# A change to a kernel

A Trainium2 kernel in raw Bass for eight cores. Each change is traced through the code before it is run; then its result is given, and at the end why.

## The inputs

From the reference program:

~~~python
D_MODEL = 1024
BATCH = 1
SEQ = 512
DEPTH = 2
ATT_HEADS = 8
ATT_KV_HEADS = 2
HEAD_DIM = 64
WINDOW = 128
ROT_DIM = HEAD_DIM // 4
ROPE_THETA = 500000.0
SGU_GROUPS = 8
SGU_GROUP_DIM = 64
CHUNK = 128
CONV_WIDTH = 3
CONV_DIM = D_MODEL
D_FF = 2816
PLE_DIM = 256
N_EVEN = (DEPTH + 1) // 2
N_ODD = DEPTH // 2
ALPHA = (2 * DEPTH) ** 0.25
BETA = (8 * DEPTH) ** -0.25
LN_EPS = 1e-5
Q_W = ATT_HEADS * HEAD_DIM
KV_W = ATT_KV_HEADS * HEAD_DIM
SGU_W = SGU_GROUPS * SGU_GROUP_DIM
AB_IN = Q_W + 2 * KV_W + 2 * SGU_W
AB_OUT = Q_W + SGU_W
kernel_name = "hybrid_gmlp_swa_shortconv_deepnorm"
_drawn_inputs = setup_inputs
def setup_inputs(seed: int = 0) -> dict:
    key = jax.random.key(seed)
    ks = jax.random.split(key, 24)
    nrm = jax.random.normal
    f32 = jnp.float32
    x = nrm(ks[0], (BATCH, SEQ, D_MODEL), f32)
    p = nrm(ks[1], (DEPTH, BATCH, SEQ, PLE_DIM), f32)
    offset = jax.random.randint(ks[2], (BATCH, 1), 0, 4096, dtype=jnp.int32)
    positions = offset + jnp.arange(SEQ, dtype=jnp.int32)[None, :]
    ln_g = 1.0 + 0.02 * nrm(ks[3], (DEPTH, 3, D_MODEL), f32)
    ln_b = 0.02 * nrm(ks[4], (DEPTH, 3, D_MODEL), f32)
    ffn_w_gate = nrm(ks[5], (DEPTH, 2, D_MODEL, D_FF), f32) * D_MODEL ** -0.5
    ffn_w_up = nrm(ks[6], (DEPTH, 2, D_MODEL, D_FF), f32) * D_MODEL ** -0.5
    ffn_w_down = nrm(ks[7], (DEPTH, 2, D_FF, D_MODEL), f32) * (D_FF ** -0.5 * BETA)
    ab_w_in = nrm(ks[8], (N_EVEN, D_MODEL, AB_IN), f32) * D_MODEL ** -0.5
    ab_sinks = nrm(ks[9], (N_EVEN, ATT_HEADS), f32)
    sgu_ln_g = 1.0 + 0.02 * nrm(ks[10], (N_EVEN, SGU_W), f32)
    sgu_ln_b = 0.02 * nrm(ks[11], (N_EVEN, SGU_W), f32)
    sgu_w_s = nrm(ks[12], (N_EVEN, SGU_GROUPS, CHUNK, CHUNK), f32) * CHUNK ** -0.5
    sgu_b_s = 1.0 + 0.1 * nrm(ks[13], (N_EVEN, SGU_GROUPS, CHUNK), f32)
    ab_w_out = nrm(ks[14], (N_EVEN, AB_OUT, D_MODEL), f32) * (AB_OUT ** -0.5 * BETA)
    sc_w_in = nrm(ks[15], (N_ODD, D_MODEL, 3 * CONV_DIM), f32) * D_MODEL ** -0.5
    sc_conv_w = nrm(ks[16], (N_ODD, CONV_WIDTH, CONV_DIM), f32) * CONV_WIDTH ** -0.5
    sc_w_out = nrm(ks[17], (N_ODD, CONV_DIM, D_MODEL), f32) * (CONV_DIM ** -0.5 * BETA)
    ple_w_proj = nrm(ks[18], (DEPTH, PLE_DIM, D_MODEL), f32) * PLE_DIM ** -0.5
    ple_w_gate = nrm(ks[19], (DEPTH, D_MODEL, D_MODEL), f32) * D_MODEL ** -0.5
    return {"x": x, "p": p, "positions": positions, "ln_g": ln_g, "ln_b": ln_b,
            "ffn_w_gate": ffn_w_gate, "ffn_w_up": ffn_w_up, "ffn_w_down": ffn_w_down,
            "ab_w_in": ab_w_in, "ab_sinks": ab_sinks, "sgu_ln_g": sgu_ln_g, "sgu_ln_b": sgu_ln_b,
            "sgu_w_s": sgu_w_s, "sgu_b_s": sgu_b_s, "ab_w_out": ab_w_out,
            "sc_w_in": sc_w_in, "sc_conv_w": sc_conv_w, "sc_w_out": sc_w_out,
            "ple_w_proj": ple_w_proj, "ple_w_gate": ple_w_gate}
def setup_inputs(seed=0):
    import zlib
    import numpy as np
    out = dict(_drawn_inputs(seed))
    spreads = {}
    factors = {'ab_sinks': 8.0, 'sgu_ln_g': 8.0, 'sgu_ln_b': 8.0, 'sgu_b_s': 3.789}
    for name, (base, spread) in spreads.items():
        noise = np.random.default_rng([zlib.crc32(name.encode()), seed]).standard_normal(out[name].shape)
        drawn = base * np.exp(spread * noise) if base else spread * noise
        out[name] = __import__('jax').numpy.asarray(drawn.astype(out[name].dtype))
    for name, factor in factors.items():
        out[name] = (out[name] * factor).astype(out[name].dtype)
    return out
~~~

## The kernel

This version passes the check below. Parts that the changes do not touch are left out, as marked.

~~~python
from contextlib import ExitStack
import concourse.bass as bass
import numpy as np
from concourse import mybir
F32 = mybir.dt.float32
F32R = mybir.dt.float32r
I32 = mybir.dt.int32
ALU = mybir.AluOpType
ACT = mybir.ActivationFunctionType
AX = mybir.AxisListType
P = 128
CORES = 8
SEQ = 512
OWN = SEQ // CORES
HALO = 2
MAIN = OWN + HALO
EARLY = 128
WIN = EARLY + MAIN
D = 1024
DT = D // P
HALF = 512
QUADS = 2
QUARTER = 256
PER = DT // QUADS
DEPTH = 2
D_FF = 2816
FT = D_FF // P
FJOBS = FT // 2
SLAB = 2048
RAW = 12
GROWN = 3
# ... lines 32 to 37 left out
GROUPS, GROUP_DIM = 8, 64
# ... lines 39 to 64 left out
    slot, after, load = [], [], []
# ... lines 66 to 83 left out
    return c1, c2, float(TWO_PI - c1 - c2)
def build_program(nc, weights, xT, pT, positions, ln_gb, sinks, sgu_gb, sgu_wT, sgu_b, conv_w,
                  consts, att_mask, sgu_mask, starts, outT):
# ... lines 87 to 93 stand in the diff
        return (PARTS[n] - 1) % RING
    ctx = ExitStack()
    with ctx:
        def sb(name, shape, dt=F32):
            return ctx.enter_context(nc.sbuf_tensor(name, shape, dt))
        def sem(name):
            return ctx.enter_context(nc.semaphore(name))
        w_hi = sb("w_hi", [P, RING, SLAB], F32R)
        w_lo, raw = [], []
        def padded(size):
            return (size + 31) // 32 * 32
        def add_slot(at):
            w_lo.append(nc.alloc_sbuf_tensor_at(f"w_lo{len(w_lo)}", [P, SLAB], F32R, offset=at))
            raw.append(nc.alloc_sbuf_tensor_at(f"raw{len(raw)}", [P, SLAB], F32, offset=at))
# ... lines 108 to 120 left out
        o_hi, o_lo = (nc.alloc_sbuf_tensor_at(f"o_{part}", [P, FT, MAIN], F32R, offset=at + i * main_size)
# ... lines 122 to 126 left out
        wide_low, wide = sb("wide_low", [P, 2, 2, WIN]), sb("wide", [P, 2, 2, WIN])
# ... lines 128 to 130 left out
        normed = {"E": nc.alloc_sbuf_tensor_at("normed_E", [P, D], F32, offset=normed_at), "M": sb("normed_M", [P, D])}
        low_rows = nc.alloc_sbuf_tensor_at("low_rows", [P, QUADS, HALF], F32R, offset=normed_at)
        stats6 = {g: sb(f"stats6_{g}", [P, 2, 6]) for g in "EM"}
        stats2 = {g: sb(f"stats2_{g}", [P, 2]) for g in "EM"}
        dev = {g: sb(f"dev_{g}", [P, 2]) for g in "EM"}
        shift = {g: sb(f"shift_{g}", [P, 1]) for g in "EM"}
# ... lines 137 to 148 left out
        spatial = {g: sb(f"spatial_{g}", [P, GROUPS, MAIN]) for g in "EM"}
        smask = {g: normed["E"][:, i * MAIN:(i + 1) * MAIN] for i, g in enumerate("EM")}
        sbias = sb("sbias", [P, GROUPS])
        ones = sb("ones", [P, 1])
        sgu_gain = sb("sgu_gain", [P, 2 * HALF])
# ... lines 154 to 159 left out
        kq = {"kE": normed["M"][:, 0:P], "kM": normed["M"][:, P:2 * P], "q": normed["M"][:, HALF:D]}
# ... lines 161 to 163 left out
        vz = {g: sb(f"vz_{g}", [P, KV, P]) for g in "EM"}
        probs = sb("probs", [P, KV, QT, WIN])
# ... lines 166 to 171 stand in the diff
        conv_c = probs[:, :, :, :].rearrange("p g j t -> p (g j t)")[:, 0:D]
        conv_cz, conv_b = sgu_gain, normed["M"]
        czT = sb("czT", [P, DT, HALO + MAIN])
        conv_y, conv_t = spatial["E"], spatial["M"]
        fold, whole = conv_c, conv_cz
        ple_s, ple_t = conv_c, conv_cz
        bank = [ctx.enter_context(nc.psum_tensor(f"bank{b}", [P, 512], F32)) for b in range(8)]
        loaded = [sem(f"loaded{s}") for s in range(RAW + GROWN)]
        hi_ready, lo_ready, slab_used = sem("hi_ready"), sem("lo_ready"), sem("slab_used")
# ... lines 181 to 186 left out
        ident_ready, spatial_ready = sem("ident_ready"), sem("spatial_ready")
# ... lines 188 to 190 left out
        xT_ready = {g: [sem(f"xT_ready_{g}{h}") for h in range(QUADS)] for g in "EM"}
        x_hi_ready = {g: [sem(f"x_hi_ready_{g}{h}") for h in range(QUADS)] for g in "EM"}
        x_lo_ready = {g: [sem(f"x_lo_ready_{g}{h}") for h in range(QUADS)] for g in "EM"}
# ... lines 194 to 202 left out
        var_ready = {g: sem(f"var_ready_{g}") for g in "EM"}
        std_ready = {g: sem(f"std_ready_{g}") for g in "EM"}
        shift_ready = {g: sem(f"shift_ready_{g}") for g in "EM"}
        normed_ready = {g: [sem(f"normed_ready_{g}{h}") for h in range(QUADS)] for g in "EM"}
        x_turned = {g: sem(f"x_turned_{g}") for g in "EM"}
# ... lines 208 to 214 left out
        probs_turned, probsT_E, probsT_M, pv_done = (sem(n) for n in ("probs_turned", "probsT_E", "probsT_M", "pv_done"))
        gelu_v, sgu_var, sgu_std, sgu_scale = (sem(n) for n in ("gelu_v", "sgu_var", "sgu_std", "sgu_scale"))
# ... lines 217 to 223 stand in the diff
        up_copied, up_whole = sem("up_copied"), sem("up_whole")
        gate_copied, gate_whole = sem("gate_copied"), sem("gate_whole")
        sig_ready, ple_ready, ple_turned = sem("sig_ready"), sem("ple_ready"), sem("ple_turned")
        TOK = {"E": EARLY, "M": MAIN, "O": OWN}
        AT = {"E": 0, "M": EARLY, "O": EARLY + HALO}
# ... lines 229 to 231 left out
        FIRST_DOWN_BANKS, DOWN_BANKS = {"E": (4, 5), "M": (6, 7)}, {"M": (1, 3), "O": (3, 5)}
        FIRST_X_BANKS, X_BANKS = {"E": (0, 0, 1), "M": (2, 1, 3)}, {"M": (7, 6, 2), "O": (7, 7, 2)}
# ... lines 234 to 240 stand in the diff
        PT_BANKS, PV_BANK, MIX_BANK, SGUT_BANK = {"E": (0, 2), "M": (4, 6)}, 0, 1, 2
        TILE_BANKS, BLOCKS = (0, 1), SLAB // P
        def last_slab_of(d):
            return FIRST["down", 0, 0] + (FT * (d + 1) - 1) // BLOCKS
# ... lines 245 to 250 left out
        def groups_of(layer, half):
            return "EM" if (layer, half) == (0, 0) else "M"
        def x_banks(layer, half):
            return FIRST_X_BANKS if (layer, half) == (0, 0) else X_BANKS
        def down_banks(layer, half):
# ... lines 256 to 262 stand in the diff
        def quad(buf, h, g):
            return buf[:, h * PER:(h + 1) * PER, AT[g]:AT[g] + TOK[g]]
        def high_cols(g):
            return slice(AT[g], AT[g] + TOK[g]) if g != "O" else slice(0, OWN)
# ... lines 267 to 270 left out
        def inner_quad(buf, h):
            return buf[:, h * PER:(h + 1) * PER, :]
        def main_parts(k, g):
            return o_hi[:, k, :], o_lo[:, k, :]
        def tiles(b, n, width, at=0):
            return bank[b][:, at:at + n * width].rearrange("p (k t) -> p k t", k=n)
# ... lines 277 to 288 left out
        def _(sp):
            sp.dma_start(x[:, :, :], xT).then_inc(x_loaded, 16)
            for n in range(2):
                sp.dma_start(raw[SLOT[n]][:, :], weights[n]).then_inc(loaded[SLOT[n]], 16)
            for n in range(2, N_SLABS):
                if n >= RAW:
                    sp.wait_ge(slab_used, SLOT_AFTER[n])
                sp.dma_start(raw[SLOT[n]][:, :], weights[n]).then_inc(loaded[SLOT[n]], 16)
# ... lines 297 to 311 left out
            sp.wait_ge(out_stored, 16 * QUADS)
        N_CONST, N_MIXER = 8, 6
        @block.gpsimd
        def _(pool):
# ... lines 316 to 321 left out
            nc.gpsimd.memset(ones[:, :], 1.0).then_inc(ones_ready, 1)
            pool.wait_ge(mixer_loaded, 16 * N_MIXER)
            for g in "EM":
                n = TOK[g]
                nc.gpsimd.tensor_tensor(spatial[g][0:n, :, :], spatial[g][0:n, :, :],
                                        smask[g][0:n, :].unsqueeze(1).broadcast_to([n, GROUPS, MAIN]),
                                        ALU.mult).then_inc(spatial_ready, 1)
        @block.scalar
        def _(act):
            done, warmed = [0], [0]
            def split_to(last):
                for n in range(done[0], min(last + 1, N_SLABS)):
                    done[0] = n + 1
                    if n in DIRECT:
                        continue
                    act.wait_ge(loaded[SLOT[n]], 16 * SLOT_LOAD[n])
                    if PARTS[n] > RING:
                        act.wait_ge(slab_used, SPLIT[PARTS[n] - 1 - RING] + 1)
                    nc.scalar.activation(w_hi[:, ring(n), :], raw[SLOT[n]][:, :], ACT.Copy).then_inc(hi_ready, 1)
# ... lines 341 to 346 left out
            for h in range(QUADS):
                k = slice(h * PER, (h + 1) * PER)
                nc.scalar.activation(x_hi[:, k, :], x[:, k, :], ACT.Copy).then_inc(first_hi, 1)
            act.wait_ge(loaded[0], 16)
            for h in range(QUADS):
                for i in (2 * h, 2 * h + 1):
                    c = slice(i * PIECE, (i + 1) * PIECE)
                    nc.scalar.activation(w_hi[:, 0, c], raw[0][:, c],
                                         ACT.Copy).then_inc(head_hi if i < HEAD - 1 else hi_ready, 1)
            act.wait_ge(loaded[1], 16)
            for half, signal in enumerate((second_hi, hi_ready)):
                c = slice(half * SLAB // 2, (half + 1) * SLAB // 2)
                nc.scalar.activation(w_hi[:, 1, c], raw[1][:, c], ACT.Copy).then_inc(signal, 1)
            done[0] = 2
            def setup():
                act.wait_ge(const_loaded, 16 * N_CONST)
                act.wait_ge(setup_ready, 5)
                nc.scalar.activation(ident_r[:, :], ident, ACT.Copy).then_inc(ident_ready, 1)
                nc.scalar.activation(p_hi[:, :], p_raw[:, :], ACT.Copy).then_inc(p_hi_ready, 1)
# ... lines 366 to 372 left out
            def first_ffn():
                def inner_high(f):
                    act.wait_ge(wide_ready, f + 1)
                    nc.scalar.activation(first_o_hi[:, f, :], wide[:, f % 2, 0, :], ACT.Copy).then_inc(wide_hi, 1)
                split_to(2)
                for f in range(FT):
# ... lines 379 to 382 left out
                    for i, (done_signal, b) in enumerate(zip((gate_done, slab_used), WIDE_BANKS[f % 2])):
# ... lines 384 to 386 left out
                        nc.scalar.activation(wide_low[:, f % 2, i, :], bank[b][:, WIN:2 * WIN],
                                             ACT.Copy).then_inc(wide_copied, 1)
# ... lines 389 to 394 left out
                for d in range(DT):
# ... lines 396 to 399 left out
                    nc.scalar.activation(wide_low[:, d % 2, 0, :], bank[TILE_BANKS[d % 2]][:, WIN:2 * WIN],
                                         ACT.Copy).then_inc(tile_copied, 1)
                warm(ACT.Sqrt)
            def ffn(layer, half):
                n0, count = FIRST["up", layer, half], FJOBS * (2 * layer + half - 1)
                def inner_high(j):
                    act.wait_ge(inner_turned, count + j + 1)
                    dst, _, src = inner_places(layer, half, j)
                    nc.scalar.activation(dst, src, ACT.Copy).then_inc(inner_hi, 1)
                for j in range(FJOBS):
                    last = n0 + 2 * j + 1
                    split_to(last + 2)
                    act.wait_ge(slab_used, last + 1)
# ... lines 413 to 422 left out
            def packed_ffn(layer, half):
                n0, count = FIRST["up", layer, half], FJOBS * (2 * layer + half - 1)
                def copy_low(j):
                    act.wait_ge(slab_used, n0 + 2 * j + 2)
                    nc.scalar.activation(low_rows[:, 0, :], bank[PACKED_UP_BANK[j % 3]][:, :], ACT.Copy).then_inc(up_copied, 1)
# ... lines 428 to 433 left out
                def inner_high(j):
                    act.wait_ge(inner_turned, count + j + 1)
                    dst, _, src = inner_places(layer, half, j)
                    nc.scalar.activation(dst, src, ACT.Copy).then_inc(inner_hi, 1)
# ... lines 438 to 450 left out
            def deviation(g, i):
                act.wait_ge(var_ready[g], i + 1)
                nc.scalar.activation(dev[g][0:TOK[g], 0:1], stats2[g][0:TOK[g], 1:2], ACT.Sqrt,
                                     bias=eps[0:TOK[g], 1:2]).then_inc(std_ready[g], 1)
# ... lines 455 to 459 left out
            def refresh(g, i, h, r, banks):
                act.wait_ge(x_turned[g], h + 1 if g == "E" else 3 * i + 3)
# ... lines 462 to 467 left out
                nc.scalar.activation(x_high(slice(h * PER, (h + 1) * PER), g), quad(x, h, g), ACT.Copy).then_inc(x_hi_ready[g][h], 1)
            def norm(layer, which, last, banks, next_func):
# ... lines 470 to 472 left out
                if g == "O":
                    for h, (signal, count) in enumerate(((half_summed, i + 1), (slab_used, last + 1))):
                        act.wait_ge(signal, count)
                        nc.scalar.activation(fold[0:OWN, h * HALF:(h + 1) * HALF], bank[banks[g][h]][OWN:2 * OWN, :],
                                             ACT.Copy).then_inc(low_copied, 1)
# ... lines 478 to 485 left out
                if (layer, which) == (0, 0):
                    split_to(last + 3)
                    deviation("E", i)
                    act.wait_ge(spatial_ready, 2)
# ... lines 490 to 494 left out
            def attention_mixer():
                kv, sv_first, su_rest, out = (FIRST[n, 0] for n in ("kv", "sv", "su_rest", "mix_out"))
                act.wait_ge(setup_ready, 5)
                for i, g in enumerate("ME"):
                    split_to(sv_first + i)
                    act.wait_ge(*((main_kv_done, 1) if g == "M" else (slab_used, kv + 1)))
                    for head in range(KV):
                        c = slice(head * HEAD_DIM, (head + 1) * HEAD_DIM)
                        nc.scalar.activation(vz[g][0:TOK[g], head, c], bank[KV_BANKS[g]][0:TOK[g], P + c.start:P + c.stop],
                                             ACT.Copy).then_inc(vz_ready, 1)
                split_to(su_rest)
                act.wait_ge(q_turned, 1)
                nc.scalar.activation(qT[:, :, :], tiles(QT_BANK, QT, MAIN), ACT.Copy).then_inc(qT_ready, 1)
                act.wait_ge(k_turned, 1)
                act.wait_ge(kz_cleared, 1)
                for head in range(KV):
                    rows = slice(head * HEAD_DIM, (head + 1) * HEAD_DIM)
                    nc.scalar.activation(kz[rows, head, :], bank[KT_BANK][rows, 0:WIN], ACT.Copy).then_inc(kz_ready, 1)
# ... lines 513 to 524 left out
                act.wait_ge(slab_used, su_rest)
# ... lines 526 to 528 left out
                act.wait_ge(slab_used, su_rest + 1)
                nc.scalar.activation(su[0:MAIN, :], bank[SU_BANK][0:MAIN, :], ACT.Gelu_apprx_tanh).then_inc(gelu_u, 1)
                for g in range(KV):
                    act.wait_ge(probs_turned, g + 1)
                    nc.scalar.activation(probsT["E"][:, g, :], bank[PT_BANKS["E"][g]][:, 0:QT * MAIN],
                                         ACT.Copy).then_inc(probsT_E, 1)
                warm(ACT.Sqrt)
                for i, g in enumerate("EM"):
                    n = TOK[g]
# ... lines 538 to 540 left out
                def scale_v(i, g):
                    n = TOK[g]
                    act.wait_ge(sgu_scale, i + 1)
                    nc.scalar.activation(sv[g][0:n, :], sv[g][0:n, :], ACT.Identity, scale=dev[g][0:n, 1:2],
                                         bias=shift[g][0:n, :]).then_inc(v_scaled, 1)
# ... lines 546 to 552 stand in the diff
                split_to(out + 3)
            def conv_mixer():
                n0, out = FIRST["conv_in", 1], FIRST["mix_out", 1]
                def copy_out(dst, h, b, last, signal):
                    act.wait_ge(slab_used, last + 1)
                    nc.scalar.activation(dst[0:MAIN, h * HALF:(h + 1) * HALF], bank[b][0:MAIN, :],
                                         ACT.Copy).then_inc(signal, 1)
                def turned_product(h):
                    act.wait_ge(cz_turned, h + 1)
                    nc.scalar.activation(czT[:, h * PER:(h + 1) * PER, HALO:HALO + MAIN], tiles((7, 2)[h], PER, MAIN),
                                         ACT.Copy).then_inc(czT_ready, 1)
                def high(h):
                    act.wait_ge(conv_ready, h + 1)
                    k = slice(h * PER, (h + 1) * PER)
                    nc.scalar.activation(pack_hi[:, k, :], conv_y[:, k, HALO:MAIN], ACT.Copy).then_inc(conv_hi, 1)
# ... lines 568 to 582 left out
            def embedding(layer):
                n0, n, packed = FIRST["ple_gate", layer], TOK[PLE_GROUP[layer]], PLE_GROUP[layer] == "O"
                for h in range(QUADS):
                    split_to(n0 + 2 * h + 3)
                    act.wait_ge(slab_used, n0 + 2 * h + 2)
                    if packed:
                        nc.scalar.activation(low_rows[:, h, :], bank[GATE_BANKS[h]][:, :], ACT.Copy).then_inc(gate_copied, 1)
# ... lines 590 to 605 left out
        def _(dve):
            done, chain = [0], [0]
            def link(ins):
                chain[0] += 1
                ins.then_inc(dve_chain, 1)
                dve.wait_ge(dve_chain, chain[0])
            def split_to(last):
                for n in range(done[0], min(last + 1, N_SLABS)):
                    done[0] = n + 1
                    if n in DIRECT:
                        continue
                    dve.wait_ge(hi_ready, PARTS[n])
                    s = ring(n)
                    nc.vector.tensor_tensor(w_lo[SLOT[n]][:, :], raw[SLOT[n]][:, :], w_hi[:, s, :].bitcast(F32),
                                            ALU.subtract).then_inc(lo_ready, 1)
            def low(dst, whole, high, signal):
                nc.vector.tensor_tensor(dst, whole, high.bitcast(F32), ALU.subtract).then_inc(signal, 1)
# ... lines 623 to 653 left out
            def reduce_by(parts):
                for part, c in parts:
                    link(nc.vector.scalar_tensor_tensor(out=a, in0=part, scalar=-c, in1=a, op0=ALU.mult, op1=ALU.add))
            def coarse_angles():
                link(nc.vector.tensor_tensor(lo, t, hi, ALU.subtract))
# ... lines 659 to 661 left out
            def table_angles():
                pi = float(np.float32(3.1415925))
                link(nc.vector.tensor_scalar(a, a, pi, -pi, ALU.min, ALU.max))
                link(nc.vector.scalar_tensor_tensor(out=t, in0=a, scalar=-1.0, in1=a, op0=ALU.mult, op1=ALU.max))
                nc.vector.tensor_scalar(t, t, -1.0, float(np.pi / 2), ALU.mult, ALU.add).then_inc(angle_ready, 1)
            def parameter_parts():
                link(nc.vector.tensor_scalar(nsink[:, :], nsink[:, :], -1.0, None, ALU.mult))
                dve.wait_ge(p_hi_ready, 1)
                low(p_lo[:, :], p_raw[:, :], p_hi[:, :], p_lo_ready)
            def gate_rest():
# ... lines 672 to 678 stand in the diff
            def first_ffn():
                def inner_low(f):
                    dve.wait_ge(wide_hi, f + 1)
                    low(first_o_lo[:, f, :], wide[:, f % 2, 0, :], first_o_hi[:, f, :], wide_lo)
                preparations = (angles, whole_turns, coarse_angles, reduced_angles, table_angles, parameter_parts)
                for f in range(FT):
                    if f >= 2:
                        dve.wait_ge(wide_lo, f - 1)
                    for i, b in enumerate(WIDE_BANKS[f % 2]):
                        dve.wait_ge(wide_copied, 2 * f + i + 1)
                        nc.vector.tensor_tensor(wide[:, f % 2, i, :], bank[b][:, 0:WIN], wide_low[:, f % 2, i, :],
                                                ALU.add).then_inc(wide_summed, 1)
# ... lines 691 to 698 stand in the diff
                    dve.wait_ge(wide_silu, f + 1)
                    nc.vector.scalar_tensor_tensor(out=wide[:, f % 2, 0, :], in0=wide[:, f % 2, 0, :], scalar=FFN_SCALE,
# ... lines 701 to 703 left out
                for d in range(DT):
# ... lines 705 to 708 left out
                    nc.vector.tensor_tensor(wide[:, d % 2, 0, :], bank[TILE_BANKS[d % 2]][:, 0:WIN], wide_low[:, d % 2, 0, :],
                                            ALU.add).then_inc(tile_whole, 1)
            def ffn(layer, half):
                n0, count = FIRST["up", layer, half], FJOBS * (2 * layer + half - 1)
                def inner_low(j):
                    dve.wait_ge(inner_hi, count + j + 1)
                    high, dst, src = inner_places(layer, half, j)
                    low(dst, src, high, inner_lo)
# ... lines 717 to 767 left out
                nc.vector.tensor_copy(quad(x_hi, h, "M"), quad(x, h, "M")).then_inc(x_hi_ready["M"][h], steps)
                dve.wait_ge(x_hi_ready["M"][h], steps * r)
                nc.vector.tensor_tensor(quad(x_lo, h, "M"), quad(x, h, "M"), quad(x_hi, h, "M").bitcast(F32),
                                        ALU.subtract).then_inc(x_lo_ready["M"][h], steps)
            def sum_statistics(g, banks, h):
                return statistics(g, [(h, sums(g, banks, h))])
            def norm(layer, which, last, banks):
# ... lines 775 to 778 left out
                def whole_sums(h):
                    if g == "O":
                        dve.wait_ge(low_copied, QUADS * PACKED.index((layer, which)) + h + 1)
# ... lines 782 to 785 left out
                    else:
                        dve.wait_ge(*((main_summed, 1) if first else (slab_used, last + 1)))
# ... lines 788 to 808 left out
                if g == "O":
                    normalise(0, HALF).then_inc(normed_ready[g][0], 2)
# ... lines 811 to 832 left out
                low(x_low(k, g), quad(x, 1, g), x_high(k, g), x_lo_ready[g][1])
                if first:
                    dve.wait_ge(early_summed, 1)
                    sum_statistics("E", banks, 0)
                    link(sum_statistics("E", banks, 1))
                    aggregate("E", QUADS, var_ready["E"])
                    dve.wait_ge(std_ready["E"], 1)
                    scale_and_shift("E", shift_ready["E"])
                    split_to(last + 4)
# ... lines 842 to 847 stand in the diff
                s, d = (t.rearrange("p (h e) -> p h e", h=heads) for t in (src, dst))
                c, sn = (t[0:n, "EM".index(g), :].unsqueeze(1).broadcast_to([n, heads, ROT]) for t in (cos, sin))
                t = rot_tmp[0:n, 0:heads, :]
# ... lines 851 to 853 left out
                link(nc.vector.tensor_tensor(d[:, :, 0:ROT], s[:, :, 0:ROT], c, ALU.mult))
                ins = nc.vector.tensor_tensor(d[:, :, 0:ROT], d[:, :, 0:ROT], t, ALU.add)
                ins.then_inc(signal, 1)
            def attention_mixer():
                q, sv_first, su_rest, out = (FIRST[n, 0] for n in ("q", "sv", "su_rest", "mix_out"))
                dve.wait_ge(table_ready, 4)
                dve.wait_ge(slab_used, q + 2)
                rotate(kq["q"][0:MAIN, :], bank[Q_BANK][0:MAIN, :], "M", HEADS, q_rotated)
                split_to(FIRST["kv", 0])
# ... lines 863 to 872 left out
                def mask_and_max(b):
                    h, pair = slice(2 * KV * b, 2 * KV * (b + 1)), probs[0:m, :, 2 * b:2 * b + 2, :]
                    for j in (2 * b, 2 * b + 1):
                        dve.wait_ge(scores_done, j + 1)
                        ins = nc.vector.scalar_tensor_tensor(
# ... lines 878 to 889 left out
                link(nc.vector.tensor_tensor(sm[0:m, 4, :], sm[0:m, 2, :], sm[0:m, 3, :], ALU.add))
                link(nc.vector.reciprocal(sm[0:m, 4, :], sm[0:m, 4, :]))
                link(nc.vector.tensor_scalar(sm[0:m, 4, :], sm[0:m, 4, :], MIX_SCALE, None, ALU.mult))
                for g in range(KV):
                    scale = sm[0:m, 4, :].rearrange("p (j g) -> p j g", g=KV)[:, :, g:g + 1]
                    nc.vector.tensor_tensor(probs[0:m, g, :, :], probs[0:m, g, :, :],
                                            scale.broadcast_to([m, QT, WIN]), ALU.mult).then_inc(probs_ready, 1)
                dve.wait_ge(gelu_v, 1)
                link(statistics("E", [(0, sv["E"][:, :])]))
                aggregate("E", 1, sgu_var)
                for g in range(KV):
                    dve.wait_ge(probs_turned, g + 1)
                    nc.vector.tensor_copy(probsT["M"][0:m, g, :],
                                          bank[PT_BANKS["M"][g]][0:m, 0:QT * MAIN]).then_inc(probsT_M, 1)
                dve.wait_ge(gelu_v, 2)
                link(statistics("M", [(0, sv["M"][0:m, :])]))
                aggregate("M", 1, sgu_var)
# ... lines 907 to 920 stand in the diff
                split_to(out + 2)
                dve.wait_ge(sguT_hi, 1)
                low(inner_quad(o_lo, 1), tiles(SGUT_BANK, PER, MAIN), inner_quad(o_hi, 1), sguT_lo)
                split_to(out + 3)
            def conv_mixer():
                n0, out, m = FIRST["conv_in", 1], FIRST["mix_out", 1], MAIN
                def gated(h):
                    c = slice(h * HALF, (h + 1) * HALF)
                    dve.wait_ge(c_ready, h + 1)
                    dve.wait_ge(slab_used, n0 + 4 * h + 4)
# ... lines 931 to 965 left out
            def embedding(layer):
                n0, r, g = FIRST["ple_gate", layer], X_OF["ple", layer], PLE_GROUP[layer]
                n = TOK[g]
                for h in range(QUADS):
                    c = slice(h * HALF, (h + 1) * HALF)
                    split_to(n0 + 3 + (h if g == "O" else 2 * h))
                    dve.wait_ge(sig_ready, QUADS * layer + h + 1)
                    nc.vector.tensor_tensor(ple_t[0:n, c], ple_s[0:n, c], bank[PLE_BANKS[layer][h]][0:n, :],
                                            ALU.mult).then_inc(ple_ready, 1)
                    dve.wait_ge(ple_turned, QUADS * layer + h + 1)
# ... lines 976 to 988 left out
        def _(pe):
# ... lines 990 to 993 left out
            def direct_slab(n, b, refresh, late):
                pe.wait_ge(loaded[SLOT[n]], 16 * SLOT_LOAD[n])
                for k in range(PER):
                    pe.wait_ge(xT_ready["M"][0], 4 * refresh - 3 + k)
                    last = nc.tensor.matmul(bank[b][0:MAIN, :], cols(x, k, "M"), raw[SLOT[n]][:, k * HALF:(k + 1) * HALF],
                                            start=k == 0, stop=False)
# ... lines 1000 to 1020 left out
            def x_job(n, banks, refresh=None, between=None, late=(None, None)):
                for s in range(QUADS):
# ... lines 1023 to 1026 left out
                    last.then_inc(slab_used, 1)
# ... lines 1028 to 1035 left out
            def out_slab(n, d, slabs, banks, groups, parts, done=slab_used, start=True):
                pe.wait_ge(lo_ready, PARTS[n])
                def product(kk, h, g):
                    k, c = 2 * d + kk, slice(kk * D + h * HALF, kk * D + (h + 1) * HALF)
                    return three_passes(bank[banks[g][h]][0:TOK[g], :], *parts(k, g), n, c,
                                        start and k == 0, k == 2 * slabs - 1)
                if d < slabs - 1 or "M" not in groups:
                    for kk in range(2):
                        for g in groups:
                            for h in range(QUADS):
                                last = product(kk, h, g)
                else:
                    for h in range(QUADS):
                        for kk in range(2):
                            last = product(kk, h, "M")
                        if h == 0:
                            last.then_inc(half_summed, 1)
                if done is not None:
                    last.then_inc(done, 1)
# ... lines 1055 to 1064 left out
            def packed_x_slab(n, s, b, refresh=None):
# ... lines 1066 to 1076 left out
                last.then_inc(slab_used, 1)
# ... lines 1078 to 1085 left out
            def packed_slab(n, d, slabs, banks):
                pe.wait_ge(lo_ready, PARTS[n])
                for h in range(QUADS):
                    for kk in range(2):
                        k, c = 2 * d + kk, slice(kk * D + h * HALF, kk * D + (h + 1) * HALF)
# ... lines 1091 to 1093 left out
                last.then_inc(slab_used, 1)
            def turn(out, src, n, width=P):
                return nc.tensor.transpose(out, src, ident[0:n, 0:n])
            def down(layer, half, ready, between):
                n0, banks = FIRST["down", layer, half], DOWN_BANKS
                for d in range(FT // 2):
                    ready(d)
                    out_slab(n0 + d, d, FT // 2, banks, "M", main_parts)
                    if d == 0:
# ... lines 1103 to 1108 stand in the diff
                    pe.wait_ge(tile_whole, d + 1)
                    h, c = d // PER, slice((d % PER) * P, (d % PER + 1) * P)
                    for g, signal in (("M", half_summed if d == PER - 1 else main_summed), ("E", early_summed)):
                        last = nc.tensor.transpose(bank[FIRST_DOWN_BANKS[g][h]][0:TOK[g], c],
                                                   wide[:, d % 2, 0, AT[g]:AT[g] + TOK[g]], ident)
                        if d == DT - 1 or (d == PER - 1 and g == "M"):
                            last.then_inc(signal, 1)
                        elif g == "E":
# ... lines 1117 to 1119 left out
                for b in range(DT * FT):
# ... lines 1121 to 1134 left out
                    last = nc.tensor.matmul(out[:, 0:WIN], w_lo[SLOT[n]][:, c], first_o_hi[:, k, :], start=False, stop=k == FT - 1)
                    if k == FT - 1:
                        last.then_inc(tile_done, 1)
                        if b % BLOCKS == BLOCKS - 1:
                            pe.wait_ge(tile_done, d + 1)
                            pe.sem_inc(slab_used, 1)
                    elif b % BLOCKS == BLOCKS - 1:
# ... lines 1142 to 1160 stand in the diff
                    nc.tensor.matmul(bank[IDLE_BANK][:, 0:WIN], kz[:, 0, 0:P], kz[:, 1, :], start=True, stop=True)
                for f in range(FT):
                    if f > 1:
# ... lines 1164 to 1166 left out
                    for i, b in enumerate(WIDE_BANKS[f % 2]):
                        for k in range(DT):
# ... lines 1169 to 1178 left out
                            c = slice((2 * k + i) * P, (2 * k + i + 1) * P)
                            nc.tensor.matmul(bank[b][:, 0:2 * WIN], w_hi[:, f % RING, c],
                                             x_parts[:, k, :, :].rearrange("p s t -> p (s t)"), start=(k == 0), stop=False)
# ... lines 1182 to 1189 stand in the diff
                def turn_inner(j):
                    pe.wait_ge(inner_ready, count + j + 1)
                    if j >= 1:
                        pe.wait_ge(inner_lo, count + j)
                    for kk in range(2):
                        last = turn(bank[TURN_BANK][:, kk * MAIN:(kk + 1) * MAIN],
                                    inner[0:MAIN, j % 2, kk * P:(kk + 1) * P], MAIN)
# ... lines 1197 to 1204 left out
            def packed_ffn(layer, half, refresh):
                n0, down0, count = FIRST["up", layer, half], FIRST["down", layer, half], FJOBS * (2 * layer + half - 1)
# ... lines 1207 to 1235 left out
            def keep_warm(products, b=IDLE_BANK):
                for _ in range(products):
                    nc.tensor.matmul(bank[b][:, 0:DEPTH * PLE_T * MAIN], ident_r[:, :], p_hi[:, :], start=True, stop=True)
            def turn_x(g, i, banks, between=None):
                n = TOK[g]
                for p in range(PER):
                    h = p // 2
                    pe.wait_ge(normed_ready[g][h], 1 if g == "E" else 2 * i + 1 + p if h == 0 else i + 1)
# ... lines 1244 to 1249 left out
            def norm(layer, which, between=None):
                pe.wait_ge(p_hi_ready, 1)
                keep_warm(BEFORE_TURN[layer, which])
                if (layer, which) in PACKED:
                    turn_x("O", 3 * layer + which, X_BANKS)
                    keep_warm(AFTER_TURN)
                else:
                    turn_x("M", 3 * layer + which, X_BANKS, between or (lambda: keep_warm(BETWEEN_TURNS)))
            def attention_mixer():
                q, su_first, kv, sv_first, su_rest, out = (FIRST[n, 0] for n in ("q", "su", "kv", "sv", "su_rest", "mix_out"))
                m, r = MAIN, X_OF[0, 0]
                x_job(q, {"M": Q_BANK}, r)
                turn_x("E", 0, FIRST_X_BANKS)
                x_slab(su_first, 0, {"M": SU_BANK}, "M").then_inc(slab_used, 1)
                x_slab(kv, 0, KV_BANKS, "M", 2 * P).then_inc(main_kv_done, 1)
                x_slab(kv, 0, KV_BANKS, "E", 2 * P, r).then_inc(slab_used, 1)
                x_slab(sv_first, 0, SV_BANKS, "E")
                pe.wait_ge(q_rotated, 1)
                for j in range(QT):
                    last = turn(bank[QT_BANK][:, j * m:(j + 1) * m], kq["q"][0:m, j * P:(j + 1) * P], m)
                last.then_inc(q_turned, 1)
# ... lines 1271 to 1276 stand in the diff
                for j in range(QT):
                    for g in range(KV):
# ... lines 1279 to 1281 left out
                for g in "EM":
                    last = x_slab(sv_first + 1, 1, SV_BANKS, g)
                last.then_inc(slab_used, 1)
                x_slab(su_rest, 1, {"M": SU_BANK}, "M").then_inc(slab_used, 1)
                for g in range(KV):
                    pe.wait_ge(probs_ready, g + 1)
                    for j in range(QT):
                        c = slice(j * m, (j + 1) * m)
                        turn(bank[PT_BANKS["E"][g]][:, c], probs[0:m, g, j, 0:EARLY], m)
                        last = turn(bank[PT_BANKS["M"][g]][0:m, c], probs[0:m, g, j, EARLY:WIN], m)
                    last.then_inc(probs_turned, 1)
                banks = {"M": OUT_BANKS[0]}
# ... lines 1294 to 1297 left out
                for g in range(KV):
                    for grp in "EM":
                        n = TOK[grp]
                        last = nc.tensor.matmul(bank[PV_BANK][:, 0:QT * m], vz[grp][0:n, g, :], probsT[grp][0:n, g, :],
                                                start=(g == 0 and grp == "E"), stop=(g == KV - 1 and grp == "M"))
                last.then_inc(pv_done, 1)
                for i, g in enumerate("EM"):
                    n = TOK[g]
                    pe.wait_ge(v_scaled, i + 1)
                    for grp in range(GROUPS):
                        c = slice(grp * GROUP_DIM, (grp + 1) * GROUP_DIM)
                        last = nc.tensor.matmul(bank[MIX_BANK][0:m, c], spatial[g][0:n, grp, :], sv[g][0:n, c],
                                                start=(g == "E" and grp == 0), stop=(g == "M" and grp == GROUPS - 1))
                last.then_inc(mixed_done, 1)
                pe.wait_ge(attT_lo, 1)
                out_slab(out, 0, 4, banks, "M", main_parts, start=False)
                pe.wait_ge(sgu_ready, 1)
# ... lines 1315 to 1321 stand in the diff
            def conv_mixer():
                n0, out, m = FIRST["conv_in", 1], FIRST["mix_out", 1], MAIN
                def turn_cz(h):
# ... lines 1325 to 1349 left out
            def embedding_products(layer, parts):
# ... lines 1351 to 1357 left out
                if (PLE_T - 1, QUADS - 1) in parts:
                    last.then_inc(slab_used, 1)
            def embedding(layer):
                n0, g = FIRST["ple_gate", layer], PLE_GROUP[layer]
                m = TOK[g]
                def turn_added(h):
                    pe.wait_ge(ple_ready, QUADS * layer + h + 1)
# ... lines 1365 to 1501 left out
~~~

## The check

Each version is built for the chip and then run in the instruction-level simulator with its race detector on. The run must end, and the outputs must be finite and agree with the reference within bounds. A version can fail by a data race, a semaphore race, a deadlock, NaN or inf, wrong values, a read of memory that it has not written, or a refusal by the build. The simulator fills memory that was never written with NaN and refuses most reads of bytes that still belong to an earlier tile. The race detector takes semaphore waits and drains, with what follows from them, as order. Queue order serves between TensorE's matmuls and transposes, except in the row-tile case below; on another engine it does not order a compute instruction's write after an earlier compute instruction's read, whatever the distance. It also counts as data races, when nothing orders them, two engines on one PSUM bank and 32-partition quadrant, reads included; two matmuls from different row tiles of one tiling mode into one bank and quadrant; and two Pool instructions in which different Q7 cores both read or both write the same 16 partitions, the cores being counted from each operand's start partition. A wait on an engine's compute instruction covers its earlier compute instructions. Most reads of SBUF or PSUM bytes last written under another tensor's name are refused, padding included.

## Change 1, to the kernel above

~~~diff
--- before.py
+++ after.py
@@ -87,7 +87,8 @@
     FIRST, N_SLABS = plan_slabs()
     GROWN_AT = FIRST["down", 0, 0] + FT // 2
     SLOT, SLOT_AFTER, SLOT_LOAD = plan_slots(N_SLABS, GROWN_AT)
-    DIRECT = {FIRST["q", 0], FIRST["up", 0, 1], FIRST["ple_gate", 0], FIRST["up", 1, 0], FIRST["conv_in", 1]}
+    DIRECT = {FIRST["q", 0], FIRST["up", 0, 1], FIRST["ple_gate", 0], FIRST["up", 1, 0], FIRST["conv_in", 1],
+              FIRST["mix_out", 0] + 1}
     SPLIT = [n for n in range(N_SLABS) if n not in DIRECT]
     PARTS = [sum(m <= n for m in SPLIT) for n in range(N_SLABS)]
     def ring(n):
@@ -166,6 +167,7 @@
         probsT = {g: t[:, :, :, :].rearrange("p a b t -> p (a b t)")[:, 0:KV * QT * MAIN].rearrange("p (g t) -> p g t", g=KV)
                   for g, t in zip("EM", (wide_low, wide))}
         sm = sb("sm", [P, 5, HEADS])
+        att_whole = wide_low[:, :, :, :].rearrange("p a b t -> p (a b t)")[:, 0:2 * MAIN].rearrange("p (j t) -> p j t", j=2)
         sv = {g: normed["E"][:, i * HALF:(i + 1) * HALF] for i, g in enumerate("EM")}
         gain, rest = sgu_gain[:, 0:HALF], sgu_gain[:, HALF:2 * HALF]
         su, mixed = (normed["M"][:, i * HALF:(i + 1) * HALF] for i in range(2))
@@ -217,7 +219,8 @@
         v_scaled, gelu_u = sem("v_scaled"), sem("gelu_u")
         ones_ready, rows_summed, rest_ready = sem("ones_ready"), sem("rows_summed"), sem("rest_ready")
         mixed_done, sgu_ready, sgu_turned = sem("mixed_done"), sem("sgu_ready"), sem("sgu_turned")
-        sguT_hi, sguT_lo, attT_hi, attT_lo = (sem(n) for n in ("sguT_hi", "sguT_lo", "attT_hi", "attT_lo"))
+        sguT_hi, sguT_lo, attT_hi, attT_lo, att_ready = (sem(n) for n in ("sguT_hi", "sguT_lo", "attT_hi", "attT_lo",
+                                                                           "att_ready"))
         c_ready, cz_ready, cz_turned, czT_ready = (sem(n) for n in ("c_ready", "cz_ready", "cz_turned", "czT_ready"))
         b_ready, b_turned, conv_ready, conv_hi, conv_lo = (sem(n) for n in ("b_ready", "b_turned", "conv_ready",
                                                                            "conv_hi", "conv_lo"))
@@ -234,7 +237,7 @@
         ADDED_BANKS = (7, 2)
         OUT_BANKS = ((3, 5), (3, 4))
         PLE_BANKS, GATE_BANKS = ((4, 5), (4, 1)), (0, 6)
-        ROWS_BANK, ROWS_AT = 4, 16
+        ROWS_BANK, ROWS_AT = 3, HALF - GROUPS
         PLE_GROUP = ("M", "O")
         Q_BANK, SU_BANK, KV_BANKS, SV_BANKS = 6, 7, {"E": 4, "M": 2}, {"E": 5, "M": 3}
         KT_BANK, QT_BANK, SCORE_BANK = 1, 0, (0, 2, 4, 6)
@@ -256,7 +259,7 @@
             return FIRST_DOWN_BANKS if (layer, half) == (0, 0) else DOWN_BANKS
         IDLE_BANK, BETWEEN_TURNS, AFTER_TURN, WARM_START = 0, 3, 14, 26
         BEFORE_TURN = {(0, 1): 19, (0, 2): 1, (1, 0): 19, (1, 1): 38, (1, 2): 20}
-        FIRST_BEFORE_TURN, FIRST_IDLE_BANK = 20, 0
+        FIRST_BEFORE_TURN, FIRST_IDLE_BANK = 3, 0
         PIECE = SLAB // HEAD
         def cols(buf, k, g):
             return buf[:, k, AT[g]:AT[g] + TOK[g]]
@@ -546,7 +549,8 @@
                 scale_v(0, "E")
                 scale_v(1, "M")
                 act.wait_ge(pv_done, 1)
-                nc.scalar.activation(inner_quad(o_hi, 0), tiles(PV_BANK, PER, MAIN), ACT.Copy).then_inc(attT_hi, 1)
+                nc.scalar.activation(o_hi[:, 0:2, :], tiles(PV_BANK, 2, MAIN), ACT.Copy).then_inc(attT_hi, 1)
+                nc.scalar.activation(att_whole, tiles(PV_BANK, 2, MAIN, 2 * MAIN), ACT.Copy).then_inc(att_ready, 1)
                 split_to(out + 2)
                 act.wait_ge(sgu_turned, 1)
                 nc.scalar.activation(inner_quad(o_hi, 1), tiles(SGUT_BANK, PER, MAIN), ACT.Copy).then_inc(sguT_hi, 1)
@@ -672,7 +676,7 @@
                 m = MAIN
                 rest3 = rest[0:m, :].rearrange("p (g e) -> p g e", g=GROUPS)
                 dve.wait_ge(rows_summed, 1)
-                link(nc.vector.tensor_tensor(rest3, rest3, bank[ROWS_BANK][0:m, 0:GROUPS].unsqueeze(2).broadcast_to([m, GROUPS, GROUP_DIM]),
+                link(nc.vector.tensor_tensor(rest3, rest3, bank[ROWS_BANK][0:m, ROWS_AT:HALF].unsqueeze(2).broadcast_to([m, GROUPS, GROUP_DIM]),
                                              ALU.mult))
                 nc.vector.tensor_tensor(rest3, rest3, sbias[0:m, :].unsqueeze(2).broadcast_to([m, GROUPS, GROUP_DIM]),
                                         ALU.add).then_inc(rest_ready, 1)
@@ -691,8 +695,6 @@
                     split_to(max(f + 2, 3))
                     if 7 <= f < 7 + len(preparations):
                         preparations[f - 7]()
-                    if f == ROWS_AT + 1:
-                        gate_rest()
                     if f > 0:
                         inner_low(f - 1)
                     dve.wait_ge(wide_summed, 2 * f + 2)
@@ -842,6 +844,8 @@
                     for h in range(QUADS):
                         dve.wait_ge(x_hi_ready["E"][h], r)
                         low(quad(x_lo, h, "E"), quad(x, h, "E"), quad(x_hi, h, "E"), x_lo_ready["E"][h])
+                        if h == 0:
+                            gate_rest()
                 split_to(last + (2 if g == "O" else 3))
             def rotate(dst, src, g, heads, signal):
                 n = TOK[g]
@@ -907,14 +911,13 @@
                 for i, g in enumerate("EM"):
                     dve.wait_ge(sgu_std, i + 1)
                     scale_and_shift(g, sgu_scale)
-                split_to(out + 1)
-                dve.wait_ge(attT_hi, 1)
-                low(inner_quad(o_lo, 0), tiles(PV_BANK, PER, MAIN), inner_quad(o_hi, 0), attT_lo)
                 dve.wait_ge(gelu_u, 1)
                 dve.wait_ge(rest_ready, 1)
                 u, own = su[0:m, :], mixed[0:m, :]
                 nc.vector.scalar_tensor_tensor(out=own, in0=u, scalar=MIX_SCALE, in1=gain[0:m, :], op0=ALU.mult, op1=ALU.mult)
                 link(nc.vector.scalar_tensor_tensor(out=u, in0=u, scalar=MIX_SCALE, in1=rest[0:m, :], op0=ALU.mult, op1=ALU.mult))
+                dve.wait_ge(attT_hi, 1)
+                low(o_lo[:, 0:2, :], tiles(PV_BANK, 2, MAIN), o_hi[:, 0:2, :], attT_lo)
                 dve.wait_ge(mixed_done, 1)
                 link(nc.vector.tensor_tensor(own, own, bank[MIX_BANK][0:m, :], ALU.mult))
                 nc.vector.tensor_tensor(own, own, u, ALU.add).then_inc(sgu_ready, 1)
@@ -1103,6 +1106,14 @@
                         add_x(banks, "M")
                     if d == 1:
                         between()
+            def row_sums(groups):
+                for grp in groups:
+                    for g in "EM":
+                        n = TOK[g]
+                        last = nc.tensor.matmul(bank[ROWS_BANK][0:MAIN, ROWS_AT + grp:ROWS_AT + grp + 1], spatial[g][0:n, grp, :],
+                                                ones[0:n, :], start=(g == "E"), stop=(g == "M"))
+                    if grp == GROUPS - 1:
+                        last.then_inc(rows_summed, 1)
             def first_down():
                 n0 = FIRST["down", 0, 0]
                 def turn_tile(d):
@@ -1142,19 +1153,15 @@
                         last.then_inc(slab_used, 1)
                     if d > 0 and k == 5:
                         turn_tile(d - 1)
+                pe.wait_ge(ones_ready, 1)
+                pe.wait_ge(spatial_ready, 2)
+                row_sums(range(GROUPS // 2))
                 turn_tile(DT - 1)
                 pe.wait_ge(p_hi_ready, 1)
-                keep_warm(FIRST_BEFORE_TURN, FIRST_IDLE_BANK)
+                for grp in range(GROUPS // 2, GROUPS):
+                    keep_warm(FIRST_BEFORE_TURN, FIRST_IDLE_BANK)
+                    row_sums((grp,))
                 turn_x("M", 0, FIRST_X_BANKS, lambda: keep_warm(BETWEEN_TURNS, FIRST_IDLE_BANK))
-            def row_sums():
-                pe.wait_ge(ones_ready, 1)
-                pe.wait_ge(spatial_ready, 2)
-                for grp in range(GROUPS):
-                    for g in "EM":
-                        n = TOK[g]
-                        last = nc.tensor.matmul(bank[ROWS_BANK][0:MAIN, grp:grp + 1], spatial[g][0:n, grp, :], ones[0:n, :],
-                                                start=(g == "E"), stop=(g == "M"))
-                last.then_inc(rows_summed, 1)
             def first_ffn():
                 pe.wait_ge(kz_cleared, 1)
                 for _ in range(WARM_START):
@@ -1182,8 +1189,6 @@
                             last = nc.tensor.matmul(bank[b][:, 0:WIN], w_lo[SLOT[f]][:, c], x_hi[:, k, :],
                                                     start=False, stop=(k == DT - 1))
                         last.then_inc(slab_used if i else gate_done, 1)
-                    if f == ROWS_AT:
-                        row_sums()
                 first_down()
             def ffn(layer, half, refresh, late=None):
                 n0, count = FIRST["up", layer, half], FJOBS * (2 * layer + half - 1)
@@ -1271,6 +1276,7 @@
                 pe.wait_ge(k_rotated, 2)
                 turn(bank[KT_BANK][:, 0:EARLY], kq["kE"][:, :], EARLY)
                 turn(bank[KT_BANK][:, EARLY:WIN], kq["kM"][0:m, :], m).then_inc(k_turned, 1)
+                pe.wait_ge(rest_ready, 1)
                 x_slab(sv_first, 0, SV_BANKS, "M").then_inc(slab_used, 1)
                 pe.wait_ge(kz_ready, KV)
                 pe.wait_ge(qT_ready, 1)
@@ -1315,7 +1321,13 @@
                 for j in range(PER):
                     last = turn(bank[SGUT_BANK][:, j * m:(j + 1) * m], mixed[0:m, j * P:(j + 1) * P], m)
                 last.then_inc(sgu_turned, 1)
-                out_slab(out + 1, 1, 4, banks, "M", main_parts, start=False)
+                pe.wait_ge(att_ready, 1)
+                pe.wait_ge(loaded[SLOT[out + 1]], 16 * SLOT_LOAD[out + 1])
+                for kk in range(2):
+                    for h in range(QUADS):
+                        last = nc.tensor.matmul(bank[OUT_BANKS[0][h]][0:m, :], att_whole[:, kk, :],
+                                                raw[SLOT[out + 1]][:, kk * D + h * HALF:kk * D + (h + 1) * HALF], start=False, stop=False)
+                last.then_inc(slab_used, 1)
                 pe.wait_ge(sguT_lo, 1)
                 for d in (2, 3):
                     out_slab(out + d, d, 4, banks, "M", main_parts, start=False)
~~~

### Trace

1. The diff, hunk by hunk.
 - `DIRECT` gains `FIRST["mix_out", 0] + 1`, which changes `SPLIT`, `PARTS` and `ring`.
 - `att_whole` is a view of `wide_low`, columns 0:132, shaped [128, 2, 66].
 - Semaphore `att_ready` is new.
 - `ROWS_BANK, ROWS_AT` goes from 4, 16 to 3, 504.
 - `FIRST_BEFORE_TURN` goes from 20 to 3.
 - ACT: one copy of four PV tiles becomes two copies of two, into `o_hi[:, 0:2, :]` and `att_whole`.
 - DVE `gate_rest` reads bank 3 columns 504:512. Its call moves from `first_ffn` to the E refresh, after h == 0.
 - DVE: `split_to(out + 1)` goes, and the `attT_lo` subtraction covers two tiles and moves below the two `su` products.
 - PE: `row_sums(groups)` moves into `first_down`.
 - PE: `wait_ge(rest_ready, 1)` is added before the M half of `sv_first`.
 - PE: `out_slab(out + 1, ...)` becomes four fp32 matmuls of `att_whole` with `raw`.

2. The direct slab. Both `split_to` functions skip n in `DIRECT`, so ACT's `hi_ready` and DVE's wait on `PARTS[n]` drop the slab together. For out + 2, `PARTS` is one lower than before on both sides, and the ring guard `SPLIT[PARTS[n] - 1 - RING] + 1` is computed from the same list. `slab_used` is still incremented once for out + 1, by `last.then_inc(slab_used, 1)`. The raw bytes are waited for with `loaded[SLOT[out + 1]]`, and no `w_lo` write touches that slot for this slab. The counts agree.

3. The new matmul operands. `att_whole[:, kk, :]` is [128, 66] fp32 and `raw` gives [128, 512] fp32, so the output is [66, 512], one bank. `direct_slab` has the same fp32 by fp32 form. With kk = 0, 1 the inner rows are tiles 2 and 3, since `tiles(PV_BANK, 2, MAIN, 2 * MAIN)` covers columns 132:264. The old call used k = 2 * 1 + kk = 2, 3. The same product is added into banks 3 and 5 with start=False, as before. The arithmetic matches, with fuller precision than three passes.

4. Do `att_whole` bytes overlap something live? `probsT["E"]` occupies columns 0:528 of `wide_low`, and PE reads it in the PV products. ACT has `act.wait_ge(pv_done, 1)` before writing `att_whole`, and `pv_done` sits on the last PV matmul. The name is `wide_low` on both sides. PE reads it after `pe.wait_ge(att_ready, 1)`. That hazard is closed.

5. Row sums. For each group, E uses start and M accumulates, into column 504 + grp. The next group's start clears bits in bank 3 but not data, by the Trainium skill's page on PSUM, and a finished column needs no bit. For grp = 0 to 3 the sums precede `turn_tile(DT - 1)`. For 4 to 7, three warm products precede each. `rows_summed` rises once, at grp = 7. `spatial_ready` 2 and `ones_ready` 1 come from Pool, which does not depend on these sums in the printed lines. No cycle shows.

6. Bank 3 afterwards. `FIRST_X_BANKS["M"]` names bank 3 among (2, 1, 3), so `turn_x("M", ...)` may write it after the sums; the columns it uses there are in lines left out. DVE reaches `gate_rest` in the E refresh, later in its queue than the M refresh. The next printed writer of bank 3 is `x_slab(sv_first, 0, SV_BANKS, "M")`, behind the new `pe.wait_ge(rest_ready, 1)`. The earlier mixer jobs go to banks 6, 7, 2, 4, 5, 0 and 1. `gate_rest` itself needs only `rows_summed`, which precedes PE's mixer, so the wait does not close a cycle.

7. DVE order around the moved subtraction. `own` and `u` are written first, and `link` waits for both. Then `attT_hi`, `low`, then `mixed_done`. PE issues the spatial mixing before it waits on `attT_lo`, so `mixed_done` is reachable. PE's out slab 0 then needs `attT_lo`, which DVE issues before waiting on `mixed_done`. `gelu_u` is on ACT before the PV copies. No deadlock. The removed `split_to(out + 1)` was the split point for slab `out + 1`, which is now in `DIRECT`: does anything keep DVE from the later `split_to(out + 2)`? PE's `out_slab(out, ...)` waits `lo_ready` at `PARTS[out]`, and `sgu_ready`, which DVE signals before that later split, is not gated by PE's `out_slab(out, ...)`. So DVE reaches `split_to(out + 2)` regardless, and PE proceeds.

8. The split PV copy. ACT now issues:
 `activation(o_hi[:, 0:2, :], tiles(PV_BANK, 2, MAIN), ...).then_inc(attT_hi, 1)`
 `activation(att_whole, tiles(PV_BANK, 2, MAIN, 2 * MAIN), ...).then_inc(att_ready, 1)`
 Both read bank 0, partitions 0 to 127: columns 0:132, then 132:264. DVE runs
 `dve.wait_ge(attT_hi, 1)`
 `low(o_lo[:, 0:2, :], tiles(PV_BANK, 2, MAIN), ...)`
 which also reads bank 0, columns 0:132, on all partitions.
 Question: is ACT's second read ordered with DVE's read? `attT_hi` becomes 1 when the first ACT copy completes, which is the moment DVE is released and ACT's second copy is next in its queue. DVE has no wait on `att_ready` before `low`; only PE waits on it. ACT has no wait between its two copies, and none on `attT_lo`. The earlier `gelu_u` and `rest_ready` waits concern instructions before the copies. Nothing orders the pair either way.

9. Do disjoint columns or read-only access save it? The Trainium skill's PSUM page states that ScalarE-read with VectorE-read on one bank × quadrant collides, disjoint columns included. The check's detector counts two engines on one bank and quadrant, reads included. All four quadrants of bank 0 are shared here. In the old code one ACT copy read all of PV_BANK before `attT_hi`, so DVE's read followed every ACT read of the bank. The split broke that.

10. Remaining places, briefly. `keep_warm` writes bank 0 after `turn_tile(DT - 1)`, which waited on `tile_whole` 8, so DVE's reads of banks 0 and 1 are finished. `inner_quad(o_hi, 1)` still fills tiles 4 to 7; `o_hi` tiles 2 and 3 are left unwritten by this mixer, but no printed matmul of it reads them now.

11. Weighing. The numbers, counts and lifetimes hold. The one fault is the unordered pair of reads of bank 0 by ACT (`att_whole`) and DVE (`low`), present on every schedule because no wait covers it. No earlier failure appears in the printed lines. The forecast is a data race by PSUM bank conflict.

Verdict before the run: it fails with a data race (chance of passing: 5 in 100).

### Result

The version failed with a data race.

~~~text
PsumBankConflict: PSUM bank conflict (core 0): DVE READ(bank0) and the earlier Activation READ(bank0) both use PSUM bank 0, partitions 0-31, and nothing orders them: the earlier instruction is Activation instruction #200 and engine DVE is only synchronized with Activation instructions through #199.
Prior Instruction I-879 : ACT Activation out=[dt.float32@wide_low_set:[[776, 128], [1, 132]]] in=[dt.float32@bank0_set+132:[[512, 128], [1, 132]], 0, 1, 0] func=ActivationFunctionType.Copy  update:S[att_ready]++1
Current Instruction I-2028 : DVE TensorTensor wait:S[attT_hi]>=1 out=[dt.float32r@o_lo_75_set:[[1452, 128], [1, 132]]] in=[dt.float32@bank0_set:[[512, 128], [1, 132]], dt.float32@o_hi_74_set:[[1452, 128], [1, 132]]] op=AluOpType.subtract  update:S[attT_lo]++1
~~~

## Trying a fix

Steps 8 and 9 found this fault. Activation #200 is the copy into `att_whole`, reading `bank0_set+132`; `attT_hi` covers Activation only through #199, the `o_hi` copy. The DVE subtraction therefore needs `att_ready`, the signal of #200, before it reads bank 0.

~~~diff
--- before.py
+++ after.py
@@ -918,4 +918,5 @@
                 link(nc.vector.scalar_tensor_tensor(out=u, in0=u, scalar=MIX_SCALE, in1=rest[0:m, :], op0=ALU.mult, op1=ALU.mult))
                 dve.wait_ge(attT_hi, 1)
+                dve.wait_ge(att_ready, 1)
                 low(o_lo[:, 0:2, :], tiles(PV_BANK, 2, MAIN), o_hi[:, 0:2, :], attT_lo)
                 dve.wait_ge(mixed_done, 1)
~~~

The wait puts both ACT reads of bank 0 before the DVE read. ACT issues the second copy directly after the first, with no wait between them, so `att_ready` cannot depend on `attT_lo` and no cycle arises. No count changes, and the wait of PE on `att_ready` stays valid. What remains is a later fault that the stop hid, likely in the direct slab or in a left-out reuse of `wide_low`; the printed waits show none. Chance of passing: 90 in 100.

The patched version passed the check.

The run confirms that the wait on `att_ready` orders both ACT reads of bank 0 before DVE's; the patched version was not run on a chip. It cures the fault and adds only the order that the pair needs, and the direct slab stays whole. Another place, not tried, is an ACT wait on `attT_lo` before the `att_whole` copy. The forecast's remark about a later fault, likely in a left-out reuse of `wide_low`, was a guess; the check found none.

## Why change 1 failed

The deciding rule is in the Trainium skill's PSUM page and in the check: two engines on one bank and quadrant with nothing to order them conflict, read against read and disjoint columns included. Before the change a single copy of `PER` tiles carried `attT_hi`, so no later ACT read of those PV results followed the signal.

A chip would be exposed too. The PSUM page reports ScalarE-read with VectorE-read as `PSUM_COLLISION`, with colliding readers mostly getting wrong data, when the accesses overlap. If DVE is already waiting, the signal releases it just as ACT's next copy starts, so overlap is then likely; this kernel on a chip is not run.

The trace in hindsight. Step 8 decided it, by asking which ACT reads `attT_hi` covers; step 9 supplied the rule.

Step 6 gives too little ground for no cycle in "needs only `rows_summed`": that is the only wait printed inside `gate_rest`, but the call also stands behind `dve.wait_ge(x_hi_ready["E"][h], r)`. That chain starts at `turn_x("E", 0, FIRST_X_BANKS)`, which PE issues ahead of its `rest_ready` wait, so the conclusion survives.

Step 6 also left bank 3's use in `turn_x("M", ...)` to unprinted lines. The patched version keeps those row sums and that wait, and it passed, so the check finds no conflict or deadlock there.

To carry over. When one engine's PSUM copy is split in two, check that another engine's access to the same bank and quadrant is ordered against each of the two reads, even if the columns are disjoint and both sides only read. Either the other engine waits for the last of the reads, as in the patch, or the later read waits until the other engine is done.
